# A change to a kernel

A Trainium2 kernel in Tile for eight cores. Each change is traced through the code before it is run; then its result is given, and at the end why.

## The inputs

From the reference program:

~~~python
D_MODEL = 2048
BATCH = 1
SEQ = 256
DEPTH = 2
POOL_WIDTH = D_MODEL // 2
POOL_WINDOWS = (2, 4, 8, 16)
POOL_GROUP = POOL_WIDTH // len(POOL_WINDOWS)
HEAD_DIM = 128
N_HEADS = (D_MODEL - POOL_WIDTH) // HEAD_DIM
N_KV = 2
GROUP_SIZE = N_HEADS // N_KV
ATT_WIDTH = N_HEADS * HEAD_DIM
KV_WIDTH = N_KV * HEAD_DIM
CMP_LEN = 32
CMP_STRIDE = 16
SLC_LEN = 64
SLC_TOPK = 16
WIN = 512
Q_BLOCK = 128
SLC_Q_CHUNK = 32
D_FF = -(-8 * D_MODEL // (3 * 256)) * 256
IN_COLS = POOL_WIDTH + ATT_WIDTH + 6 * KV_WIDTH + 3 * N_HEADS
NORM_EPS = 1e-6
NEG_INF = -1e30
FORCE_BONUS = 1e3
kernel_name = "hymba_pool_nsa_alibi_adaln_block"
_drawn_inputs = setup_float32
def setup_float32(seed: int = 0) -> dict:
    key = jax.random.key(0)
    ks = jax.random.split(key, 17)
    f32 = jnp.float32
    nrm = lambda k, shape, s: jax.random.normal(k, shape, f32) * s
    L = DEPTH
    return {
        "x": nrm(ks[0], (BATCH, SEQ, D_MODEL), 1.0),
        "c": nrm(ks[1], (BATCH, D_MODEL), 1.0),
        "w_ada": nrm(ks[2], (L, D_MODEL, 6 * D_MODEL), 0.5 * D_MODEL ** -0.5),
        "b_ada": nrm(ks[3], (L, 6 * D_MODEL), 0.02),
        "norm_g": 1.0 + nrm(ks[4], (L, 2, D_MODEL), 0.05),
        "w_in": nrm(ks[5], (L, D_MODEL, IN_COLS), D_MODEL ** -0.5),
        "q_gain": 1.0 + nrm(ks[6], (L, HEAD_DIM), 0.05),
        "k_gain": 1.0 + nrm(ks[7], (L, 3, HEAD_DIM), 0.05),
        "pe_cmp": nrm(ks[8], (L, 2, CMP_LEN, HEAD_DIM), 0.5),
        "w_cmp1": nrm(ks[9], (L, 2, CMP_LEN * HEAD_DIM, HEAD_DIM), (CMP_LEN * HEAD_DIM) ** -0.5),
        "w_cmp2": nrm(ks[10], (L, 2, HEAD_DIM, HEAD_DIM), HEAD_DIM ** -0.5),
        "w_pool": nrm(ks[11], (L, len(POOL_WINDOWS), POOL_GROUP, POOL_GROUP), POOL_GROUP ** -0.5),
        "pool_scale": 1.0 + nrm(ks[12], (L, POOL_WIDTH), 0.05),
        "w_out": nrm(ks[13], (L, D_MODEL, D_MODEL), D_MODEL ** -0.5),
        "w_gate_up": nrm(ks[14], (L, D_MODEL, 2 * D_FF), D_MODEL ** -0.5),
        "w_down": nrm(ks[15], (L, D_FF, D_MODEL), D_FF ** -0.5),
    }
def setup_float32(seed=0):
    import zlib
    import numpy as np
    out = dict(_drawn_inputs(seed))
    spreads = {}
    factors = {'q_gain': 8.0, 'k_gain': 8.0, 'pool_scale': 4.175}
    for name, (base, spread) in spreads.items():
        noise = np.random.default_rng([zlib.crc32(name.encode()), seed]).standard_normal(out[name].shape)
        drawn = base * np.exp(spread * noise) if base else spread * noise
        out[name] = __import__('jax').numpy.asarray(drawn.astype(out[name].dtype))
    for name, factor in factors.items():
        out[name] = (out[name] * factor).astype(out[name].dtype)
    return out
def setup_inputs():
    return {k: jnp.asarray(v).astype(jnp.bfloat16) for k, v in setup_float32(0).items()}
~~~

## The kernel

This version passes the check below. Parts that the changes do not touch are left out, as marked.

~~~python
import numpy as np
import ml_dtypes
import concourse.bass as bass
from concourse import mybir
ALL = ("core_a", "core_b", "hbm")
AF = mybir.ActivationFunctionType
OP = mybir.AluOpType
AX = mybir.AxisListType
BF = mybir.dt.bfloat16
F32 = mybir.dt.float32
GROUPS = [list(range(8))]
T, D, L = 256, 2048, 2
# ... lines 13 to 15 left out
BLOCKS = [[0], [1]]
# ... lines 17 to 28 left out
def _tables():
# ... lines 30 to 47 left out
    cols = np.zeros((8, 128, 16), np.float32)
# ... lines 49 to 61 left out
    return alibi.astype(ml_dtypes.bfloat16), pool.astype(ml_dtypes.bfloat16), cols
def kernel(tc, ins, outs):
# ... lines 64 to 68 left out
    cols_d = nc.inline_tensor(cols_np, name="cols_tab")
    ident_d = nc.inline_tensor(np.eye(128, dtype=np.float32), name="ident_tab")
    identb_d = nc.inline_tensor(np.eye(128, dtype=ml_dtypes.bfloat16), name="identb_tab")
    SYNC = mybir.DependencyInfo(mybir.DependencyClass.Sync, mybir.DependencyReason.DATA)
    stream = []
    def wdma(out_ap, in_ap, cost=1.0):
        d = nc.sync.dma_start(out=out_ap, in_=in_ap)
        n = 2 * cost
        for e in out_ap.shape:
            n *= e
        after = 0
        for prev, pn in reversed(stream):
            if after + n > WINDOW_BYTES:
                tc.add_manual_dep(d.ins, prev.ins.name, SYNC, reason="weight stream window")
                break
            after += pn
        stream.append((d, n))
        return d
    pid = nc.sync.partition_id()
    rr = pid % 4
    gg = pid // 4
    vpid = nc.vector.partition_id()
    cst = tc.sbuf_pool(name="cst", bufs=1)
    wp = tc.sbuf_pool(name="wp", bufs=1)
    ap_ = tc.sbuf_pool(name="act", bufs=1)
    ps_acc = tc.psum_pool(name="ps_acc", bufs=4)
    ps_sm = tc.psum_pool(name="ps_sm", bufs=4)
    with cst as cst, wp as wp, ap_ as act, ps_acc as ps_acc, ps_sm as ps_sm:
        def acc(shape, dt=F32):
            return ps_acc.tile(shape, dt, name="acc", tag="acc")
# ... lines 99 to 124 stand in the diff
        def load_ada(l, j):
            t = wp.tile([128, 16, 256], BF, name=f"ada{j}", tag=f"ada{j % 3}")
            src = ins["w_ada"][l, :, bass.ds(pid * 256 + j * 2048, 256)].rearrange("(k p) n -> p k n", p=128)
# ... lines 128 to 158 stand in the diff
            wdma(wo[:, 0:8], src[:, 0:8])
            wdma(wo[:, 8:16], src[:, 8:16])
            W[l]["o"] = wo
        def load_gu(l):
            ts = []
            for k4 in range(4):
                t = wp.tile([128, 4, 2, 768], BF, name=f"w_gu{k4}")
                for k in range(4):
                    kk = k4 * 4 + k
                    s = ins["w_gate_up"][l, kk * 128 : (kk + 1) * 128, :].rearrange("p (s c n) -> p s c n", s=2, c=8)
                    wdma(t[:, k, :, 0:FF], s[:, :, bass.ds(pid, 1), :].rearrange("p s c n -> p s (c n)"))
                ts.append(t)
# ... lines 171 to 178 stand in the diff
                src = ins["w_down"][l, 0:640, q * 512 : q * 512 + 512].rearrange("(k p) n -> p k n", p=128)
                wdma(t[:, 0:3], src[:, 0:3])
# ... lines 181 to 188 stand in the diff
                for i in range(L):
                    wdma(
                        pe_raw[32 * i : 32 * i + 32, :],
                        ins["pe_cmp"][i, 0].rearrange("l (h d) -> l h d", h=2)[:, bass.ds(rr % 2, 1), :].rearrange("l h d -> l (h d)"),
# ... lines 193 to 203 stand in the diff
            load_ada(l, 4)
            load_gu(l)
            load_ada(l, 5)
            load_down(l)
        vps = small([128, 58], BF)
        nc.tensor.transpose(vps[:], vr[:], identb[0:58, 0:58])
        vc = cst.tile([128, 58], F32, name="vc")
        nc.vector.tensor_copy(vc[:], vps[:])
        th = cst.tile([128, 16], F32, name="cth")
        nc.scalar.activation(th[:], vc[:, 0:16], AF.Tanh, scale=0.5)
        cs = cst.tile([128, 16], F32, name="cs")
        nc.vector.scalar_tensor_tensor(out=cs[:], in0=th[:], scalar=1.0, in1=vc[:, 0:16], op0=OP.add, op1=OP.mult)
        cond = cst.tile([128, 16], BF, name="cond")
        nc.vector.tensor_scalar(out=cond[:], in0=cs[:], scalar1=0.5, scalar2=None, op0=OP.mult)
        qg = cst.tile([128, 2], F32, name="qg")
        nc.vector.tensor_scalar(out=qg[:], in0=vc[:, 48:50], scalar1=128.0**-0.5, scalar2=None, op0=OP.mult)
        mg = cst.tile([128, 2], F32, name="mg")
        for l in range(L):
            k = 50 + 3 * l
            nc.vector.tensor_scalar(out=mg[:, l : l + 1], in0=vc[:, k + 1 : k + 2], scalar1=cols[:, 1:2], scalar2=cols[:, 3:4], op0=OP.mult, op1=OP.add)
# ... lines 224 to 233 stand in the diff
                nc.tensor.transpose(xps[:, ft, tt * 128 : tt * 128 + 128], xa[:, tt, ft * 128 : ft * 128 + 128], identb[:])
        X = []
        for b, blk in enumerate(BLOCKS):
            n = 128 * len(blk)
            xt = act.tile([128, 2, n], F32, name=f"x{b}_0")
            nc.vector.tensor_copy(xt[:], xps[:, :, blk[0] * 128 : blk[0] * 128 + n])
            X.append(xt)
        MOD = [dict() for _ in range(L)]
        def ada(l, j):
            w = W[l]["ada", j]
            p = small([128, 2])
            for ft in range(2):
                for k in range(16):
                    nc.tensor.matmul(p[:, ft : ft + 1], lhsT=w[:, k, ft * 128 : ft * 128 + 128], rhs=cond[:, k : k + 1], start=k == 0, stop=k == 15)
            m = cst.tile([128, 2], F32, name=f"mod{l}_{j}")
            c0 = 16 + 12 * l + 2 * j
            nc.vector.tensor_tensor(out=m[:], in0=p[:], in1=vc[:, c0 : c0 + 2], op=OP.add)
            if j in (1, 4):
                g0 = 40 + 4 * l + (0 if j == 1 else 2)
                nc.vector.scalar_tensor_tensor(out=m[:], in0=m[:], scalar=1.0, in1=vc[:, g0 : g0 + 2], op0=OP.add, op1=OP.mult)
            if j == 5:
                nc.vector.tensor_scalar(out=m[:], in0=m[:], scalar1=0.5, scalar2=None, op0=OP.mult)
            MOD[l][j] = m
# ... lines 257 to 267 left out
        def rsq(p, m, scale, expo, nm):
# ... lines 269 to 274 left out
        def bcast(r, blk_n, nm, psum=None):
# ... lines 276 to 279 left out
        def norm_send(l, b, which):
            nb = len(BLOCKS[b])
            n = 128 * nb
            xt = X[b]
            w = 2 * (n + 1)
            wt = w + 2 * nb
            snd = act.tile([128, wt], BF, name=f"snd{b}")
            sv = snd[:, 0:w].rearrange("p (f n) -> p f n", f=2)
            gp, sh = MOD[l][1 if which == 0 else 4], MOD[l][0 if which == 0 else 3]
            sq = act.tile([128, 2, n], BF, name=f"xsq{b}")
            nc.scalar.activation(sq[:], xt[:], AF.Square)
            p = small([128, nb])
            for i in range(nb):
                for ft in range(2):
                    nc.tensor.matmul(p[:, i : i + 1], lhsT=sq[:, ft, i * 128 : i * 128 + 128], rhs=ones[:], start=ft == 0, stop=ft == 1)
            for ft in range(2):
                nc.vector.tensor_scalar(out=sv[:, ft, 0:n], in0=xt[:, ft, :], scalar1=gp[:, ft : ft + 1], scalar2=None, op0=OP.mult)
            nc.vector.tensor_copy(sv[:, :, n : n + 1], sh[:].rearrange("p (f o) -> p f o", o=1))
            nc.vector.tensor_copy(snd[:, w:wt].bitcast(F32), p[:])
            rcv = act.tile([128, 8, wt], BF, name=f"rcv{which}_{b}", tag=f"rcv_{b}")
            gather(rcv[:], snd[:])
            R[b] = rcv
        def rstd(b, which):
            nb = len(BLOCKS[b])
            n = 128 * nb
            rcv = R[b]
            w = 2 * (n + 1)
            ss = act.tile([128, nb], F32, name=f"ss{b}")
            nc.vector.tensor_reduce(out=ss[:], in_=rcv[:, :, w : w + 2 * nb].bitcast(F32).rearrange("p r t -> p t r"), axis=AX.X, op=OP.add)
            r = rsq(ss[:], nb, 1.0 / D, cols[:, 6 : 6 + nb], f"x{b}")
            yield
            bp = bcast(r, nb, "x")
            bc = act.tile([128, n], F32, name=f"rbc{which}_{b}", tag=f"rbc_{b}")
            nc.scalar.copy(bc[:], bp[:])
# ... lines 314 to 317 left out
        def proj_mm(b, lhs, m):
            n = 128 * len(BLOCKS[b])
# ... lines 320 to 323 left out
        def proj_ev(b, p, m, nm):
            n = 128 * len(BLOCKS[b])
            bias = act.tile([128, 1], F32, name=f"{nm}_b{b}")
            nc.vector.tensor_copy(bias[0:m], p[0:m, n : n + 1])
            t = act.tile([128, n], F32, name=f"{nm}_t{b}", tag=f"{dict(u0='hg', u1='mn').get(nm, nm)}_t{b}")
            nc.vector.tensor_tensor(out=t[0:m], in0=p[0:m, 0:n], in1=BC[b][0:m, :], op=OP.mult)
            return t, bias
        def headnorm(t, bias, b, gain, expo, dst, nm):
            nb = len(BLOCKS[b])
# ... lines 333 to 338 stand in the diff
            r = rsq(p[:], nb, 1.0 / 128, expo, f"{nm}{b}")
            m = act.tile([128, n], F32, name=f"{nm}_m{b}", tag=f"hn_m{b}")
            nc.vector.tensor_scalar(out=m[:], in0=t[:], scalar1=bias[:], scalar2=None, op0=OP.add)
            yield
# ... lines 343 to 348 stand in the diff
            t = act.tile([128, 1], F32, name="hidpe")
            nc.vector.tensor_copy(t[:], p[:])
            KV[l]["hidpe"] = t
        KV = [dict() for _ in range(L)]
        R, BC = {}, {}
        def dims(b):
            n = 128 * len(BLOCKS[b])
            if len(BLOCKS) == 1:
                return n, 0, 15
            return (n, 0, 7) if b == 0 else (n, 7, 15)
        def kv_stage(l, b):
            n, jl, jh = dims(b)
            nb = n // 128
            t0 = BLOCKS[b][0] * 128
            nj = jh - jl
            kvw = n + 32
            kch = KV[l]["kch"]
            snd = act.tile([128, kvw], BF, name=f"kvs{b}")
            if 2 * nj < 32:
                nc.gpsimd.memset(snd[:, n + 2 * nj : kvw], 0.0)
            rs = rstd(b, 0)
            next(rs)
            ph = proj_mm(b, lambda k: W[l]["hg"][:, k, :], 88)
# ... lines 372 to 388 stand in the diff
            gr = act.tile([128, n], F32, name=f"gr{b}")
            nc.vector.tensor_scalar(out=gr[64:88, :], in0=t[64:88, :], scalar1=bias[64:88], scalar2=None, op0=OP.add)
            yield
            for _ in hn:
                pass
            rk = act.tile([128, 8, kvw], BF, name=f"rkv{b}")
            gather(rk[:], snd[:])
            KV[l]["rk", b] = rk
            gp = small([128, nb, 3])
            for i in range(nb):
                nc.tensor.matmul(gp[:, i, :], lhsT=gr[64:88, i * 128 : i * 128 + 128], rhs=cols[64:88, 8:11], start=True, stop=True)
            gt = act.tile([128, nb, 3], F32, name=f"gt{b}")
            nc.scalar.activation(gt[:], gp[:], AF.Tanh, scale=0.5)
            gates = act.tile([128, nb, 3], F32, name=f"gates{b}")
            nc.vector.tensor_scalar(out=gates[:], in0=gt[:], scalar1=1.0, scalar2=0.5, op0=OP.add, op1=OP.mult)
            if BLOCKS[b][0] == 0:
                nc.vector.tensor_scalar(out=gates[:, 0, 0:1], in0=gates[:, 0, 0:1], scalar1=cols[:, 4:5], scalar2=None, op0=OP.mult)
            KV[l]["gates", b] = gates
        def qu_stage(l, b):
            nb = len(BLOCKS[b])
            n = 128 * nb
            s2 = act.tile([128, 2 * n], BF, name=f"s2_{b}")
            KV[l]["s2", b] = s2
            pq = proj_mm(b, lambda k: W[l]["q"][:, k, :], 128)
            tq, bq = proj_ev(b, pq, 128, "q")
# ... lines 414 to 425 stand in the diff
            tu, bu = proj_ev(b, pu1, 128, "u1")
            nc.scalar.activation(uT[:, 1, :], tu[:], AF.Identity, bias=bu[:])
            yield
            zp = small([128, nb, 128])
            for i in range(nb):
                for ct in range(2):
                    nc.tensor.matmul(zp[:, i, :], lhsT=uT[:, ct, i * 128 : i * 128 + 128], rhs=W[l]["pl"][:, ct, :], start=ct == 0, stop=ct == 1)
            z = act.tile([128, nb, 128], BF, name=f"z{b}")
            nc.scalar.copy(z[:], zp[:])
            KV[l]["z", b] = z
            yield
            pp = small([128, n])
            for i, tt in enumerate(BLOCKS[b]):
# ... lines 439 to 445 left out
            nc.vector.tensor_scalar(out=s2[:, 0:n], in0=pp[:], scalar1=vc[:, 56 + l : 57 + l], scalar2=None, op0=OP.mult)
        def zfind(l, tt):
            for b, blk in enumerate(BLOCKS):
                if tt in blk:
                    return KV[l]["z", b][:, blk.index(tt), :]
        def kfind(l, kt):
            for b, blk in enumerate(BLOCKS):
                if kt in blk:
                    return KV[l]["kv", b], KV[l]["v", b], blk.index(kt)
        def attend(l, b):
            n, jl, jh = dims(b)
            nj = jh - jl
            nb = n // 128
            s2, gates, qT, kcT = KV[l]["s2", b], KV[l]["gates", b], KV[l]["qT", b], KV[l]["kcT"]
            rk = KV[l]["rk", b]
            kv = act.tile([128, 4, n + 32], BF, name=f"kvg{b}")
            nc.vector.tensor_copy(
                kv[:].bitcast(mybir.dt.uint16), rk[:].bitcast(mybir.dt.uint16)[:, bass.ds((vpid // 4) * 4, 4), :]
            )
# ... lines 465 to 470 stand in the diff
                sp = acc([128, 2, nk * 128])
                SP[i] = sp
                for s in range(2):
                    nc.tensor.matmul(sp[:, s, :], lhsT=identb[:], rhs=alibi[:, tt, 0 : nk * 128], start=True, stop=False)
                    for kt in range(nk):
                        kk, _, ki = kfind(l, kt)
                        nc.tensor.matmul(
                            sp[:, s, kt * 128 : kt * 128 + 128],
                            lhsT=qT[:, i * 128 : i * 128 + 128],
                            rhs=kk[:, 2 * s, ki * 128 : ki * 128 + 128],
# ... lines 481 to 493 stand in the diff
                nc.vector.tensor_reduce(out=NM[i][:, 1:3], in_=SP[i][:], axis=AX.X, op=OP.max, negate=True)
            yield
            vps_ = small([128, nb, 2, 128], BF)
            for i in range(nb):
                for s in range(2):
                    nc.tensor.transpose(vps_[:, i, s, :], kv[:, 1 + 2 * s, i * 128 : i * 128 + 128], identb[:])
            kp = small([128, nj])
            nc.tensor.matmul(kp[:], lhsT=W[l]["c2"][:, 0, :], rhs=hb[:, 0, :], start=True, stop=True)
            ksq = act.tile([128, nj], BF, name=f"ksq{b}")
            nc.scalar.activation(ksq[:], kp[:], AF.Square)
            kf = act.tile([128, nj], F32, name=f"kf{b}")
            nc.vector.tensor_copy(kf[:], kp[:])
            vp = small([nj, 128])
            nc.tensor.matmul(vp[:], lhsT=hb[:, 1, :], rhs=W[l]["c2"][:, 1, :], start=True, stop=True)
            for i, tt in enumerate(BLOCKS[b]):
# ... lines 509 to 514 left out
            vcm = act.tile([nj, 128], BF, name=f"vcm{b}")
            nc.vector.tensor_copy(vcm[:], vp[:])
            KV[l]["cmp"].append((vcm, jl, jh))
            yield
            ss_ = small([nj, 1])
            nc.tensor.matmul(ss_[:], lhsT=ksq[:], rhs=ones[:], start=True, stop=True)
            r = rsq(ss_[:], 1, 1.0 / 128, cols[0:nj, 6:7], f"kc{b}")
            yield
            bp = small([128, nj])
            nc.tensor.matmul(bp[:], lhsT=r[:].to_broadcast([nj, 128]), rhs=ident[0:nj, 0:nj], start=True, stop=True)
            nc.vector.scalar_tensor_tensor(out=kcT[:, jl:jh], in0=kf[:], scalar=vc[:, 50 + 3 * l : 51 + 3 * l], in1=bp[:], op0=OP.mult, op1=OP.mult)
            for i, tt in enumerate(BLOCKS[b]):
                nk = tt + 1
                njt = 7 if (len(BLOCKS) == 2 and b == 0) else 15
                cmps = KV[l]["cmp"][: (1 if njt == 7 else None)]
                P, sm, nm = PP[i], SM[i], NM[i]
# ... lines 531 to 549 left out
                for ci, (_, a0, a1) in enumerate(cmps):
                    nc.tensor.transpose(tp[0 : a1 - a0, 2 * nk + ci, :], Pc[:, a0:a1], identb[:])
# ... lines 552 to 554 left out
                for ci, (_, a0, a1) in enumerate(cmps):
                    nc.scalar.copy(PTc[0 : a1 - a0, ci, :], tp[0 : a1 - a0, 2 * nk + ci, :])
                yield
                op_ = small([128, 128])
                first = True
                for s in range(2):
                    for kt in range(nk):
                        _, vv, vi = kfind(l, kt)
                        nc.tensor.matmul(op_[:], lhsT=vv[:, vi, s, :], rhs=PT[:, s * nk + kt, :], start=first, stop=False)
                        first = False
                for ci, (vcm_, a0, a1) in enumerate(cmps):
                    nc.tensor.matmul(op_[:], lhsT=vcm_[:], rhs=PTc[0 : a1 - a0, ci, :], start=False, stop=ci == len(cmps) - 1)
                nc.scalar.copy(s2[:, n + i * 128 : n + i * 128 + 128], op_[:])
            rc = act.tile([128, 8, 2 * n], BF, name=f"rc2_{b}", tag=f"b8_{b}")
            gather(rc[:], s2[:])
            KV[l]["rc", b] = rc
        def out_stage(l, b):
            n = 128 * len(BLOCKS[b])
            rc = KV[l]["rc", b]
            p = acc([128, 2, n])
            for ft in range(2):
                for s in range(2):
                    for r in range(8):
                        nc.tensor.matmul(
                            p[:, ft, :],
                            lhsT=W[l]["o"][:, s * 8 + r, ft * 128 : ft * 128 + 128],
                            rhs=rc[:, r, s * n : s * n + n],
                            start=s == 0 and r == 0,
                            stop=s == 1 and r == 7,
                        )
            xn = act.tile([128, 2, n], F32, name=f"x{b}_1")
            g1 = MOD[l][2]
# ... lines 587 to 601 stand in the diff
            for i in range(6):
                p = acc([128, 2, n + 1])
                m = 128 if i < 5 else 64
                for h in range(2 if i < 5 else 1):
                    for k in range(16):
                        g = gu[k // 4]
                        lhs = g[:, k % 4, h, i * 128 : i * 128 + 128] if i < 5 else g[:, k % 4, 0, 640:768]
                        nc.tensor.matmul(p[:, h, :], lhsT=lhs, rhs=ktile(R[b], k, n), start=k == 0, stop=k == 15)
                if i == 0:
                    for _ in rs:
                        pass
                bc = BC[b]
                bb = act.tile([128, 3], F32, name=f"gub{b}", tag=f"gub{b}_{i % 2}")
                gs = act.tile([128, 2, n], F32, name=f"gs{b}", tag=f"gs{b}_{i % 2}")
                if i < 5:
                    nc.vector.tensor_copy(bb[:, 0:2], p[:, :, n])
                    nc.vector.tensor_tensor(out=gs[:], in0=p[:, :, 0:n], in1=bc[:].rearrange("p (o n) -> p o n", o=1).to_broadcast([128, 2, n]), op=OP.mult)
                else:
                    nc.vector.tensor_copy(bb[0:m, 0:1], p[0:m, 0, n : n + 1])
                    nc.vector.tensor_copy(bb[0:m, 1:2], p[64 : 64 + m, 0, n : n + 1])
                    nc.vector.tensor_tensor(out=gs[0:m, 0, :], in0=p[0:m, 0, 0:n], in1=bc[0:m, :], op=OP.mult)
                    nc.vector.tensor_tensor(out=gs[0:m, 1, :], in0=p[64 : 64 + m, 0, 0:n], in1=bc[64 : 64 + m, :], op=OP.mult)
                nc.vector.tensor_scalar(out=bb[0:m, 2:3], in0=bb[0:m, 0:1], scalar1=0.5, scalar2=None, op0=OP.mult)
                th = act.tile([128, n], F32, name=f"th{b}", tag=f"th{b}_{i % 2}")
# ... lines 626 to 631 stand in the diff
                nc.vector.scalar_tensor_tensor(out=A[0:m, i, :], in0=gs[0:m, 1, :], scalar=bb[0:m, 1:2], in1=p1[0:m], op0=OP.add, op1=OP.mult)
        def down_stage(l, b):
            n = 128 * len(BLOCKS[b])
            A = KV[l]["A", b]
            snd = act.tile([128, 8, 2 * n], BF, name=f"ys{b}", tag=f"b8_{b}")
            d, last = W[l]["d"]
            for s in range(8):
                p = acc([128, 2 * n])
                for ft in range(2):
                    for k in range(6):
                        c0 = s * 256 + ft * 128
                        lhs = d[c0 // 512][:, k, c0 % 512 : c0 % 512 + 128] if k < 5 else last[:, c0 : c0 + 128]
                        nc.tensor.matmul(p[:, ft * n : ft * n + n], lhsT=lhs, rhs=A[:, k, :], start=k == 0, stop=k == 5)
                if s % 2:
                    nc.scalar.copy(snd[:, s, :], p[:])
                else:
                    nc.vector.tensor_copy(snd[:, s, :], p[:])
                if s % 2:
                    yield
            rc = act.tile([128, 8, 2 * n], BF, name=f"yr{b}")
            alltoall(rc[:], snd[:])
            KV[l]["yr", b] = rc
        def sum_stage(l, b):
            n = 128 * len(BLOCKS[b])
            rc = KV[l]["yr", b]
            p = acc([128, 2 * n])
            for r in range(8):
                nc.tensor.matmul(p[:], lhsT=identb[:], rhs=rc[:, r, :], start=r == 0, stop=r == 7)
            xn = act.tile([128, 2, n], F32, name=f"x{b}_0")
            g2 = MOD[l][5]
            for ft in range(2):
                nc.vector.scalar_tensor_tensor(
                    out=xn[:, ft, :], in0=p[:, ft * n : ft * n + n], scalar=g2[:, ft : ft + 1], in1=X[b][:, ft, :], op0=OP.mult, op1=OP.add
                )
            X[b] = xn
        def final(b):
            nb = len(BLOCKS[b])
            snd = act.tile([128, nb, 256], BF, name=f"fs{b}", tag=f"b8_{b}")
            for i in range(nb):
                p = small([128, 256])
                for ft in range(2):
                    nc.tensor.transpose(p[:, ft * 128 : ft * 128 + 128], X[b][:, ft, i * 128 : i * 128 + 128], ident[:])
                nc.vector.tensor_copy(snd[:, i, :], p[:])
            rc = act.tile([128, 8, nb * 256], BF, name=f"fr{b}", tag=f"yr{b}")
            gather(rc[:], snd[:].rearrange("p t f -> p (t f)"))
            FIN[b] = rc
        FIN = {}
        def store(b):
            for i, tt in enumerate(BLOCKS[b]):
                eng = nc.sync if b % 2 == 0 else nc.scalar
                eng.dma_start(
                    out=out[0, tt * 128 : tt * 128 + 128, :].rearrange("p (r f) -> p r f", r=8),
                    in_=FIN[b][:, :, i * 256 : i * 256 + 256],
                )
# ... lines 686 to 748 stand in the diff
~~~

## The check

Each version is built for the chip and then run in the instruction-level simulator with its race detector on. The run must end, and the outputs must be finite and agree with the reference within bounds. A version can fail by a data race, a semaphore race, a deadlock, NaN or inf, wrong values, a read of memory that it has not written, or a refusal by the build. The simulator fills memory that was never written with NaN and refuses most reads of bytes that still belong to an earlier tile. Tile gives a tile its slot at its first write; tiles of one tag take their slots in the order in which the code first writes them, while other ready work may be reordered; a deadlock over slots is found when the kernel is built.

## Change 1, to the kernel above

~~~diff
--- before.py
+++ after.py
@@ -99,26 +99,27 @@
         def small(shape, dt=F32):
             return ps_sm.tile(shape, dt, name="smps", tag="smps")
         vr = cst.tile([58, 128], BF, name="vr")
+        cols = cst.tile([128, 16], F32, name="cols")
+        xa = cst.tile([128, 2, 256], BF, name="xa")
+        identb = cst.tile([128, 128], BF, name="identb")
+        ident = cst.tile([128, 128], F32, name="ident")
         nc.scalar.dma_start(out=vr[0:16, :], in_=ins["c"].rearrange("o (k p) -> (o k) p", p=128))
-        identb = cst.tile([128, 128], BF, name="identb")
-        nc.sync.dma_start(out=identb[:], in_=identb_d[:, :])
-        xa = cst.tile([128, 2, 256], BF, name="xa")
-        nc.sync.dma_start(out=xa[:], in_=ins["x"][0].rearrange("(t p) f -> p t f", p=128))
-        ident = cst.tile([128, 128], F32, name="ident")
-        nc.sync.dma_start(out=ident[:], in_=ident_d[:, :])
-        for l in range(L):
-            nc.sync.dma_start(
-                out=vr[16 + 12 * l : 28 + 12 * l, :],
-                in_=ins["b_ada"][l : l + 1, :].rearrange("o (j c e) -> (o j) c e", j=6, c=8)[:, bass.ds(pid, 1), :].rearrange(
-                    "j c (f p) -> j (c f) p", p=128
-                ),
-            )
+        nc.scalar.dma_start(out=identb[:], in_=identb_d[:, :])
+        nc.scalar.dma_start(out=xa[:], in_=ins["x"][0].rearrange("(t p) f -> p t f", p=128))
+        nc.scalar.dma_start(out=ident[:], in_=ident_d[:, :])
         nc.scalar.dma_start(out=vr[40:48, :], in_=ins["norm_g"].rearrange("l i (f p) -> (l i f) p", p=128))
         nc.scalar.dma_start(out=vr[48:50, :], in_=ins["q_gain"][:, :])
         nc.scalar.dma_start(out=vr[50:56, :], in_=ins["k_gain"].rearrange("l i p -> (l i) p"))
         nc.scalar.dma_start(out=vr[56:58, :], in_=ins["pool_scale"][:, :])
-        cols = cst.tile([128, 16], F32, name="cols")
-        nc.sync.dma_start(out=cols[:], in_=cols_d[bass.ds(pid, 1)].rearrange("o p n -> p (o n)"))
+        def pid_loads():
+            for l in range(L):
+                nc.sync.dma_start(
+                    out=vr[16 + 12 * l : 28 + 12 * l, :],
+                    in_=ins["b_ada"][l : l + 1, :].rearrange("o (j c e) -> (o j) c e", j=6, c=8)[:, bass.ds(pid, 1), :].rearrange(
+                        "j c (f p) -> j (c f) p", p=128
+                    ),
+                )
+            nc.sync.dma_start(out=cols[:], in_=cols_d[bass.ds(pid, 1)].rearrange("o p n -> p (o n)"))
         ones = cst.tile([128, 1], BF, name="ones")
         nc.vector.memset(ones[:], 1.0)
         W = [dict() for _ in range(L)]
@@ -128,31 +129,32 @@
             for k0, k1 in ((0, 6), (6, 11), (11, 16)):
                 wdma(t[:, k0:k1], src[:, k0:k1])
             W[l]["ada", j] = t
-        def load_in(l):
-            w = ins["w_in"][l]
-            def col(o, n):
-                return w[:, bass.ds(o, n)].rearrange("(k p) n -> p k n", p=128)
+        def col(l, o, n):
+            return ins["w_in"][l][:, bass.ds(o, n)].rearrange("(k p) n -> p k n", p=128)
+        def load_kv(l):
             hg = wp.tile([128, 16, 88], BF, name="w_hg")
-            wdma(hg[:, :, 0:64], col((rr // 2) * 256 + gg * 128 + (rr % 2) * 64 + 2048, 64), 2.0)
-            wdma(hg[:, :, 64:88], w[:, 3584:3608].rearrange("(k p) n -> p k n", p=128), 2.0)
+            wdma(hg[:, :, 0:64], col(l, (rr // 2) * 256 + gg * 128 + (rr % 2) * 64 + 2048, 64), 2.0)
+            wdma(hg[:, :, 64:88], ins["w_in"][l][:, 3584:3608].rearrange("(k p) n -> p k n", p=128), 2.0)
             mn = wp.tile([128, 16, 128], BF, name="w_mn")
             for h in (0, 8):
-                wdma(mn[:, h : h + 8], col(rr * 256 + gg * 128 + 2560, 128)[:, h : h + 8], 2.0)
+                wdma(mn[:, h : h + 8], col(l, rr * 256 + gg * 128 + 2560, 128)[:, h : h + 8], 2.0)
+            c1 = wp.tile([64, 32, 128], BF, name="w_c1")
+            c1s = ins["w_cmp1"][l, 0].rearrange("(l h d) n -> h d l n", l=32, h=2)[bass.ds(rr % 2, 1)].rearrange("h d l n -> d (h l) n")
+            for h in (0, 16):
+                wdma(c1[:, h : h + 16], c1s[:, h : h + 16], 2.0)
+            W[l].update(hg=hg, mn=mn, c1=c1)
+        def load_qu(l):
             wq = wp.tile([128, 16, 128], BF, name="w_q")
             for h in (0, 8):
-                wdma(wq[:, h : h + 8], col(pid * 128 + 1024, 128)[:, h : h + 8], 2.0)
+                wdma(wq[:, h : h + 8], col(l, pid * 128 + 1024, 128)[:, h : h + 8], 2.0)
             wu = wp.tile([128, 16, 256], BF, name="w_u")
-            wdma(wu[:, 0:8], col((pid // 2) * 256, 256)[:, 0:8])
-            wdma(wu[:, 8:16], col((pid // 2) * 256, 256)[:, 8:16])
-            W[l].update(hg=hg, mn=mn, q=wq, u=wu)
-        def load_cmp(l):
-            c1 = wp.tile([64, 32, 128], BF, name="w_c1")
-            wdma(c1[:], ins["w_cmp1"][l, 0].rearrange("(l h d) n -> h d l n", l=32, h=2)[bass.ds(rr % 2, 1)].rearrange("h d l n -> d (h l) n"))
+            wdma(wu[:, 0:8], col(l, (pid // 2) * 256, 256)[:, 0:8])
+            wdma(wu[:, 8:16], col(l, (pid // 2) * 256, 256)[:, 8:16])
             c2 = wp.tile([128, 2, 128], BF, name="w_c2")
             wdma(c2[:], ins["w_cmp2"][l].rearrange("i p n -> p i n"))
             wpl = wp.tile([128, 2, 128], BF, name="w_pl")
             wdma(wpl[:], ins["w_pool"][l, 0].rearrange("(k p) n -> p k n", p=128))
-            W[l].update(c1=c1, c2=c2, pl=wpl)
+            W[l].update(q=wq, u=wu, c2=c2, pl=wpl)
         def load_out(l):
             wo = wp.tile([128, 16, 256], BF, name="w_o")
             src = ins["w_out"][l].rearrange("(k p) n -> p k n", p=128)
@@ -171,8 +173,6 @@
             W[l]["gu"] = ts
         def load_down(l):
             ts = []
-            last = wp.tile([128, 2048], BF, name="w_dl")
-            nc.gpsimd.memset(last[64:128, :], 0.0)
             wdma(last[0:64, :], ins["w_down"][l, 640:704, :])
             for q in range(4):
                 t = wp.tile([128, 5, 512], BF, name=f"w_d{q}")
@@ -181,8 +181,16 @@
                 wdma(t[:, 3:5], src[:, 3:5])
                 ts.append(t)
             W[l]["d"] = (ts, last)
+        last = cst.tile([128, 2048], BF, name="w_dl")
+        AT = []
+        for b, blk in enumerate(BLOCKS):
+            AT.append(cst.tile([128, 6, 128 * len(blk)], BF, name=f"A{b}"))
+            nc.gpsimd.memset(AT[b][64:128, 5, :], 0.0)
+        nc.gpsimd.memset(last[64:128, :], 0.0)
         for l in range(L):
             load_ada(l, 0)
+            if l == 0:
+                pid_loads()
             load_ada(l, 1)
             if l == 0:
                 pe_raw = cst.tile([64, 64], BF, name="pe_raw")
@@ -193,11 +201,11 @@
                     )
                 alibi = cst.tile([128, 2, 272], BF, name="alibi")
                 ptab = cst.tile([128, 3, 128], BF, name="ptab")
-            load_in(l)
+            load_kv(l)
+            load_qu(l)
             if l == 0:
                 wdma(alibi[:], alibi_d[bass.ds(pid, 1)].rearrange("o p t n -> p (o t) n"))
                 wdma(ptab[:], pool_d[bass.ds(pid // 2, 1)].rearrange("o p t n -> p (o t) n"))
-            load_cmp(l)
             load_ada(l, 2)
             load_out(l)
             load_ada(l, 3)
@@ -224,10 +232,7 @@
             nc.vector.scalar_tensor_tensor(
                 out=mg[:, l : l + 1], in0=vc[:, k + 2 : k + 3], scalar=cols[:, 2:3], in1=mg[:, l : l + 1], op0=OP.mult, op1=OP.add
             )
-        peps = small([64, 64], BF)
-        nc.tensor.transpose(peps[:], pe_raw[:], identb[0:64, 0:64])
         peT = cst.tile([64, 64], BF, name="peT")
-        nc.vector.tensor_copy(peT[:], peps[:])
         xps = small([128, 2, 256], BF)
         for tt in range(2):
             for ft in range(2):
@@ -333,6 +338,7 @@
             n = 128 * nb
             sq = act.tile([128, n], BF, name=f"{nm}_sq{b}")
             nc.scalar.activation(sq[:], t[:], AF.Square, bias=bias[:])
+            yield
             p = small([128, nb])
             for i in range(nb):
                 nc.tensor.matmul(p[:, i : i + 1], lhsT=sq[:, i * 128 : i * 128 + 128], rhs=ones[:], start=True, stop=True)
@@ -343,6 +349,10 @@
             bp = bcast(r, nb, nm)
             nc.vector.scalar_tensor_tensor(out=dst, in0=m[:], scalar=gain, in1=bp[:], op0=OP.mult, op1=OP.mult)
         def pe_bias(l):
+            if l == 0:
+                peps = small([64, 64], BF)
+                nc.tensor.transpose(peps[:], pe_raw[:], identb[0:64, 0:64])
+                nc.vector.tensor_copy(peT[:], peps[:])
             p = small([128, 1])
             for i in range(32):
                 nc.tensor.matmul(p[:], lhsT=W[l]["c1"][:, i, :], rhs=peT[:, 32 * l + i : 32 * l + i + 1], start=i == 0, stop=i == 31)
@@ -372,17 +382,20 @@
             pm = proj_mm(b, lambda k: W[l]["mn"][:, k, :], 128)
             for _ in rs:
                 pass
+            tm, bm = proj_ev(b, pm, 128, "mn")
+            hn = headnorm(tm, bm, b, mg[:, l : l + 1], expo2[:, 0:nb], snd[:, 0:n], "mn")
+            next(hn)
             t, bias = proj_ev(b, ph, 88, "hg")
             nc.scalar.activation(kch[:, t0 : t0 + n], t[0:64, :], AF.Identity, bias=bias[0:64])
-            tm, bm = proj_ev(b, pm, 128, "mn")
-            hn = headnorm(tm, bm, b, mg[:, l : l + 1], expo2[:, 0:nb], snd[:, 0:n], "mn")
-            yield
+            yield
+            next(hn)
+            if KV[l].get("hidpe") is None:
+                pe_bias(l)
             hp = small([128, nj])
             for i in range(32):
                 nc.tensor.matmul(
                     hp[:], lhsT=W[l]["c1"][:, i, :], rhs=kch[:, i + 16 * jl : i + 16 * (jh - 1) + 1 : 16], start=i == 0, stop=i == 31
                 )
-            next(hn)
             nc.vector.tensor_scalar(
                 out=snd[:, n : n + 2 * nj].bitcast(F32), in0=hp[:], scalar1=KV[l]["hidpe"][:], scalar2=0.5, op0=OP.add, op1=OP.mult
             )
@@ -414,12 +427,14 @@
             qT = act.tile([128, n], BF, name=f"qT{b}")
             KV[l]["qT", b] = qT
             hn = headnorm(tq, bq, b, qg[:, l : l + 1], cols[:, 6 : 6 + nb], qT[:], "q")
+            next(hn)
+            yield
             pu0 = proj_mm(b, lambda k: W[l]["u"][:, k, 0:128], 128)
             next(hn)
-            yield
             uT = act.tile([128, 2, n], BF, name=f"uT{b}")
             tu, bu = proj_ev(b, pu0, 128, "u0")
             nc.scalar.activation(uT[:, 0, :], tu[:], AF.Identity, bias=bu[:])
+            yield
             pu1 = proj_mm(b, lambda k: W[l]["u"][:, k, 128:256], 128)
             for _ in hn:
                 pass
@@ -465,6 +480,13 @@
             KV[l]["kv", b] = kv
             v = act.tile([128, nb, 2, 128], BF, name=f"v{b}")
             KV[l]["v", b] = v
+            hv = kv[:, :, n : n + 2 * nj].bitcast(F32)
+            hs = act.tile([128, 2, nj], F32, name=f"hs{b}")
+            nc.vector.tensor_tensor(out=hs[:], in0=hv[:, 0:4:2, :], in1=hv[:, 1:4:2, :], op=OP.add)
+            th = act.tile([128, 2, nj], F32, name=f"hth{b}")
+            nc.scalar.activation(th[:], hs[:], AF.Tanh)
+            hb = act.tile([128, 2, nj], BF, name=f"hb{b}")
+            nc.vector.scalar_tensor_tensor(out=hb[:], in0=th[:], scalar=1.0, in1=hs[:], op0=OP.add, op1=OP.mult)
             SP = {}
             for i, tt in enumerate(BLOCKS[b]):
                 nk = tt + 1
@@ -481,13 +503,6 @@
                             start=False,
                             stop=kt == nk - 1,
                         )
-            hv = kv[:, :, n : n + 2 * nj].bitcast(F32)
-            hs = act.tile([128, 2, nj], F32, name=f"hs{b}")
-            nc.vector.tensor_tensor(out=hs[:], in0=hv[:, 0:4:2, :], in1=hv[:, 1:4:2, :], op=OP.add)
-            th = act.tile([128, 2, nj], F32, name=f"hth{b}")
-            nc.scalar.activation(th[:], hs[:], AF.Tanh)
-            hb = act.tile([128, 2, nj], BF, name=f"hb{b}")
-            nc.vector.scalar_tensor_tensor(out=hb[:], in0=th[:], scalar=1.0, in1=hs[:], op0=OP.add, op1=OP.mult)
             NM, SM, PP = {}, {}, {}
             for i, tt in enumerate(BLOCKS[b]):
                 NM[i] = act.tile([128, 3], F32, name=f"nm{tt}")
@@ -587,15 +602,13 @@
             for ft in range(2):
                 nc.vector.scalar_tensor_tensor(out=xn[:, ft, :], in0=p[:, ft, :], scalar=g1[:, ft : ft + 1], in1=X[b][:, ft, :], op0=OP.mult, op1=OP.add)
             X[b] = xn
-        def tails(l):
-            for q in range(4):
-                t = W[l]["gu"][q]
-                nc.gpsimd.tensor_copy(t[:, :, 0, 704:768], t[:, :, 1, 640:704])
+        def tails(l, q):
+            t = W[l]["gu"][q]
+            nc.scalar.copy(t[:, :, 0, 704:768], t[:, :, 1, 640:704])
         def gu_stage(l, b):
             n = 128 * len(BLOCKS[b])
-            A = act.tile([128, 6, n], BF, name=f"A{b}")
+            A = AT[b]
             KV[l]["A", b] = A
-            nc.gpsimd.memset(A[64:128, 5, :], 0.0)
             gu = W[l]["gu"]
             rs = rstd(b, 1)
             next(rs)
@@ -626,6 +639,8 @@
                 nc.scalar.activation(th[0:m], gs[0:m, 0, :], AF.Tanh, scale=0.5, bias=bb[0:m, 2:3])
                 gb = act.tile([128, n], F32, name=f"gb{b}", tag=f"gb{b}_{i % 2}")
                 nc.scalar.activation(gb[0:m], gs[0:m, 0, :], AF.Identity, bias=bb[0:m, 0:1])
+                if b == 0 and i < 4:
+                    tails(l, i)
                 yield
                 p1 = act.tile([128, n], F32, name=f"p1{b}", tag=f"p1{b}_{i % 2}")
                 nc.vector.scalar_tensor_tensor(out=p1[0:m], in0=th[0:m], scalar=1.0, in1=gb[0:m], op0=OP.add, op1=OP.mult)
@@ -686,63 +701,72 @@
         expo2 = cst.tile([128, 2], F32, name="expo2")
         for i in range(2):
             nc.vector.tensor_copy(expo2[:, i : i + 1], cols[:, 0:1])
-        def run(g):
-            for _ in g:
-                pass
-        def weave(*gens):
-            live = list(gens)
-            while live:
-                for g in list(live):
+        def run(g, n=1000):
+            for _ in range(n):
+                try:
+                    next(g)
+                except StopIteration:
+                    return
+        def go(seq, **gens):
+            for w in seq.split():
+                if w[0] in "0123456789":
+                    ada(int(w[0]), int(w[1]))
+                elif w in gens and callable(gens[w]):
+                    gens[w]()
+                else:
                     try:
-                        next(g)
+                        next(gens[w])
                     except StopIteration:
-                        live.remove(g)
-        def steps(*fns):
-            for f in fns:
-                f()
-                yield
+                        pass
+            for g in gens.values():
+                if not callable(g):
+                    run(g)
         E = mybir.EngineType
-        with tc.manual_schedule(engines={E.PE, E.DVE, E.Activation}):
+        with tc.manual_schedule(engines={E.PE, E.DVE, E.Activation, E.Pool}):
             ada(0, 0)
             ada(0, 1)
             norm_send(0, 0, 0)
             norm_send(0, 1, 0)
-            pe_bias(0)
+            G = {}
             for l in range(L):
                 KV[l]["kch"] = act.tile([64, 256], BF, name="kch")
                 KV[l]["kcT"] = act.tile([128, 16], BF, name="kcT")
                 KV[l]["cmp"] = []
-                weave(kv_stage(l, 0), kv_stage(l, 1))
-                weave(qu_stage(l, 0), qu_stage(l, 1))
-                weave(attend(l, 0), steps(lambda: ada(l, 2)), attend(l, 1))
-                ada(l, 3)
-                ada(l, 4)
-                out_stage(l, 0)
-                norm_send(l, 0, 1)
-                out_stage(l, 1)
-                norm_send(l, 1, 1)
-                tails(l)
-                run(gu_stage(l, 0))
-                ada(l, 5)
-                run(gu_stage(l, 1))
-                run(down_stage(l, 0))
-                g = down_stage(l, 1)
-                next(g)
-                next(g)
+                A = dict(kA=kv_stage(l, 0), qA=qu_stage(l, 0), aA=attend(l, 0))
+                B = dict(kB=kv_stage(l, 1), qB=qu_stage(l, 1), aB=attend(l, 1))
+                F = dict(
+                    oA=lambda: (out_stage(l, 0), norm_send(l, 0, 1)),
+                    oB=lambda: (out_stage(l, 1), norm_send(l, 1, 1)),
+                )
+                FA = dict(gA=gu_stage(l, 0), dA=down_stage(l, 0))
+                if l == 0:
+                    go(
+                        "kA kB kA kB kA kB qA qB qA qB qA qB qA qB qA qB "
+                        "02 aA aA aB aA aB aA aB aA aB aA aB aB 03 04 oA oB "
+                        "gA gA gA gA gA gA gA 05 dA dA dA dA dA",
+                        **A, **B, **F, **FA,
+                    )
+                else:
+                    go(
+                        "kA qA dP kA qA kA dP dP dP dP dP qA qA qA 12 aA aA 13 aA sP aA aA aA "
+                        "kB qB kB qB kB 14 oA qB qB qB gA aB gA aB gA aB gA aB gA aB gA aB gA "
+                        "dA dA oB dA dA dA 15",
+                        **A, **B, **F, **FA, dP=G["dB"], sP=lambda: (sum_stage(0, 1), norm_send(1, 1, 0)),
+                    )
+                gB = gu_stage(l, 1)
+                G["dB"] = down_stage(l, 1)
                 if l + 1 < L:
-                    ada(l + 1, 0)
-                    ada(l + 1, 1)
+                    go(
+                        "10 gB gB gB 11 gB sA gB gB gB",
+                        gB=gB, sA=lambda: (sum_stage(0, 0), norm_send(1, 0, 0)),
+                    )
                     pe_bias(l + 1)
-                sum_stage(l, 0)
-                if l + 1 < L:
-                    norm_send(l + 1, 0, 0)
                 else:
-                    final(0)
-                run(g)
-                sum_stage(l, 1)
-                if l + 1 < L:
-                    norm_send(l + 1, 1, 0)
-                else:
+                    go(
+                        "gB gB gB gB sA gB gB gB dB",
+                        gB=gB, sA=lambda: (sum_stage(l, 0), final(0)), dB=G["dB"],
+                    )
+                    sum_stage(l, 1)
                     final(1)
             store(0)
             store(1)
~~~

### Trace

1. The diff, hunk by hunk.
   - Constants: `cols`, `xa`, `identb`, `ident` are declared early; three loads move to the scalar queue; `pid_loads()` holds the `vr` rows 16:40 and the `cols` load.
   - Loads: `load_in`/`load_cmp` become `load_kv` (`w_hg`, `w_mn`, `w_c1` in two halves) and `load_qu`.
   - `last` and `AT[b]` move to `cst`, each zeroed once.
   - `peps`, its transpose and the copy into `peT` move into `pe_bias`.
   - `headnorm` gains a `yield` after Square.
   - `kv_stage`, `qu_stage`: `next(hn)` calls and yields move. `pe_bias` is called in `kv_stage` when `hidpe` is missing.
   - `attend`: the `hs`/`th`/`hb` block moves ahead of the scores.
   - `tails(l, q)` runs on ScalarE inside `gu_stage`; the `A` memset goes.
   - The driver: `go` with order strings; Pool joins the manual engines; layer 1 interleaves block 0, all of layer 0's `dB`, and block 1.

2. Is every row of `vr` and `cols` written before use? `pid_loads()` is called at `l == 0` inside the load loop, which precedes the `vps` transpose and `mg`. Rows 0:16, 16:28, 28:40, 40:48, 48:50, 50:56 and 56:58 cover 58. This closes.

3. Does the once-zeroed `last` survive two layers? `wdma(last[0:64, :], ...)` touches rows 0:64 only, and the memset rows 64:128 only. For `AT`, `A[0:m, i, :]` at i = 5 has m = 64, so rows 64:128 of plane 5 stay zero. Layer 1's load of `last` comes after layer 0's `dB` reads, an ordinary write-after-read on one tile. Both closed.

4. Are the tail columns ready for i = 5? `nc.scalar.copy(t[:, :, 0, 704:768], t[:, :, 1, 640:704])` runs at `b == 0 and i < 4`, so q = 0..3 at i = 0..3. The first reader is `g[:, k % 4, 0, 640:768]` at i = 5 of block 0. The source lies inside the loaded 0:704. Block 1's `gu_stage` comes later in both layers. The operands are SBUF bf16 on ScalarE, which is legal.

5. Do the order strings match the generators? `kv_stage` has two yields of its own, so three calls; `qu_stage` has four, so five; `gu_stage` has six, so seven; `down_stage` yields at s = 1, 3, 5, 7, so five. Layer 0 gives three `kA`, five `qA`, seven `gA`, five `dA`. Layer 1 gives three `kA`, five `qA`, and six `dP`, whose sixth meets StopIteration and is ignored. `go` finishes leftovers. The counts hold. `attend` has a yield possibly in left-out lines; six calls are given each time.

6. Does the weight stream wait on a slot released too late? With tag `ada{j % 3}`, ada(1,5) takes the slot of ada(1,2), consumed at "12". Only `w_d*` and `last` follow it in the stream, needed at layer 1's `dA`, which is after "12". `w_c1` of layer 1 waits for `kB` of layer 0, and `pe_bias(1)` runs after that. No cycle here.

7. Do the PSUM tags hold tiles across the new yields? `proj_ev` evacuates in the step that fills `pm`, `pq`, `pu0` or `pu1`. `p` in `headnorm` goes into `rsq` before the yield. `ss_`, `zp` and `op_` are read in their own step. `SP[i]` does cross steps, but at most both blocks' are live, of 4 `acc` slots. No fault shows here.

8. Do `act` tags, one slot each (`bufs=1`), survive the interleave? The shared tags are `hg_t{b}` (hg, u0), `mn_t{b}` (mn, u1) and `hn_m{b}` (headnorm of mn and of q). In layer 0 the string is "kA kB kA kB kA kB qA ...", so every `kv_stage` ends before any `qu_stage` starts, and the three tags are used in turn.

9. Layer 1 starts "kA qA dP kA qA kA". Running it by hand for block 0:
   - kA, step 1: `hn = headnorm(tm, ...)`, `next(hn)` runs Square and stops at the new yield; `t` (hg) is formed; yield.
   - qA, step 1: `tq`, `next(hn)` runs Square for q; yield.
   - dP: two column groups of the previous layer's down projection.
   - kA, step 2: `next(hn)` runs `p`, `rsq`, and `m = act.tile([128, n], F32, name=f"{nm}_m{b}", tag=f"hn_m{b}")`, written by a VectorE `tensor_scalar`; then it stops at the second yield. `mn_m0` now holds the only slot of `hn_m0`. `gr` reads the hg `t`; yield.
   - qA, step 2: `pu0`, then `next(hn)` runs the same lines for q. `q_m0` is first written by a VectorE `tensor_scalar` into tag `hn_m0`.
   - kA, step 3: `for _ in hn: pass` runs `bcast` and `scalar_tensor_tensor(out=dst, in0=m[:], ...)`, the last read of `mn_m0`, on VectorE.

10. Can the q write get a slot? It needs the release of `mn_m0`, which depends on its reader in kA step 3. That reader is a VectorE instruction issued after the q write. Is the order on VectorE free to change? The loop lies in `with tc.manual_schedule(engines={E.PE, E.DVE, E.Activation, E.Pool})`, so VectorE keeps the order of the code; the Trainium skill's PSUM page also describes that engine's queue as strict FIFO. The write waits for a read behind it on the same queue.

11. Does some line give `hn_m0` two slots? `ap_ = tc.sbuf_pool(name="act", bufs=1)` and the `act.tile` call passes only name and tag. Does `mn`'s read happen earlier? The only read of `m` follows the second yield of `headnorm`, and between kA's second `next(hn)` and its third call `kv_stage` does not touch `hn`. So the cycle stands. The other shared tags: u0's `hg_t0` in qA step 2 follows `gr`'s read in kA step 2, and u1's `mn_t0` comes in qA step 3 after kA has ended; both are fine.

12. Block 1 repeats it: "kB qB kB qB kB" writes `q_m1` before the read of `mn_m1`.

13. Remaining places. In `attend`, `hs`/`hb` read `kv` after its copy, and `hb`'s uses follow. `sP` needs `dP` finished, and six calls precede it. `norm_send(1, 1, 0)` reuses `rcv_1` after layer 0's `gB`. Nothing fails before step 9's cycle.

14. Weighing: the cycle on `hn_m0` follows from the fixed order and one slot, on every schedule, and a slot cycle is found when the kernel is built. It would be met before any numeric or race question. The forecast is a deadlock in layer 1's start.

Verdict before the run: it deadlocks (chance of passing: 4 in 100).

### Result

The version deadlocked.

~~~text
concourse.bass_interp.DeadlockException: Deadlock detected!
Tile ada3_257 (needed by I-258, InstDMACopy from kernel.py::75) is waiting for a slot of tag 'ada0' of pool 'wp' (bufs=1); all of that tag's slots are held by ada0_223.
If the tiles on a line above must be live at the same time, raise bufs= for their tag or give some of them another tag.
Core 0, ins I-259, InstDMACopy from kernel.py::75 deadlocked waiting for instruction I-258, InstDMACopy from kernel.py::75 to start in instruction I-259
Core 0, ins I-260, InstDMACopy from kernel.py::75 deadlocked waiting for instruction I-259, InstDMACopy from kernel.py::75 to start in instruction I-260
Core 0, ins I-266, InstDMACopy from kernel.py::75 deadlocked waiting for instruction I-264, InstDMACopy from kernels/tile_own_8f2be951
~~~

## Trying a fix

The ids fit layer 1: ada0_223 is its j = 0 tile, ada3_257 its j = 3 tile, I-258 to I-260 that tile's three loads. The slot frees at ada(1, 0), "10", which PE reaches after layer 0's "dA". Both load_down calls precede all compute, so with one `last` in `cst` layer 0's k = 5 matmuls read what layer 1 loads, behind I-258 in the stream. The move of `last` closed this cycle; step 3 had that order wrong. Each layer needs its own tile. A 64-row tile in `wp` with a 64-row product needs neither padding, a Pool memset nor a second 4 KiB region. The cut I-266 line, waiting for I-264, is the queue behind. Separately, the cycle of steps 9 to 12 on hn_m0 and hn_m1 is mended by adding the bias in place.

~~~diff
--- before.py
+++ after.py
@@ -174,5 +174,6 @@
         def load_down(l):
             ts = []
-            wdma(last[0:64, :], ins["w_down"][l, 640:704, :])
+            last = wp.tile([64, 2048], BF, name="w_dl")
+            wdma(last[:], ins["w_down"][l, 640:704, :])
             for q in range(4):
                 t = wp.tile([128, 5, 512], BF, name=f"w_d{q}")
@@ -182,10 +183,8 @@
                 ts.append(t)
             W[l]["d"] = (ts, last)
-        last = cst.tile([128, 2048], BF, name="w_dl")
         AT = []
         for b, blk in enumerate(BLOCKS):
             AT.append(cst.tile([128, 6, 128 * len(blk)], BF, name=f"A{b}"))
             nc.gpsimd.memset(AT[b][64:128, 5, :], 0.0)
-        nc.gpsimd.memset(last[64:128, :], 0.0)
         for l in range(L):
             load_ada(l, 0)
@@ -344,9 +343,8 @@
                 nc.tensor.matmul(p[:, i : i + 1], lhsT=sq[:, i * 128 : i * 128 + 128], rhs=ones[:], start=True, stop=True)
             r = rsq(p[:], nb, 1.0 / 128, expo, f"{nm}{b}")
-            m = act.tile([128, n], F32, name=f"{nm}_m{b}", tag=f"hn_m{b}")
-            nc.vector.tensor_scalar(out=m[:], in0=t[:], scalar1=bias[:], scalar2=None, op0=OP.add)
+            nc.vector.tensor_scalar(out=t[:], in0=t[:], scalar1=bias[:], scalar2=None, op0=OP.add)
             yield
             bp = bcast(r, nb, nm)
-            nc.vector.scalar_tensor_tensor(out=dst, in0=m[:], scalar=gain, in1=bp[:], op0=OP.mult, op1=OP.mult)
+            nc.vector.scalar_tensor_tensor(out=dst, in0=t[:], scalar=gain, in1=bp[:], op0=OP.mult, op1=OP.mult)
         def pe_bias(l):
             if l == 0:
@@ -657,5 +655,5 @@
                         c0 = s * 256 + ft * 128
                         lhs = d[c0 // 512][:, k, c0 % 512 : c0 % 512 + 128] if k < 5 else last[:, c0 : c0 + 128]
-                        nc.tensor.matmul(p[:, ft * n : ft * n + n], lhsT=lhs, rhs=A[:, k, :], start=k == 0, stop=k == 5)
+                        nc.tensor.matmul(p[:, ft * n : ft * n + n], lhsT=lhs, rhs=A[0 : (128 if k < 5 else 64), k, :], start=k == 0, stop=k == 5)
                 if s % 2:
                     nc.scalar.copy(snd[:, s, :], p[:])
~~~

Layer 0's down projection now waits only for its own load, and layer 1's `w_dl` waits for the last `dP`, as `w_d*` do. The 64-row product drops only zero terms. Without `hn_m`, the normalised t stays live longer, but u1 writes `mn_t` only after the third kv step. No region is added. The remaining risk is another slot or collective order in left-out lines, hidden until now; it weighs moderately. Chance of passing: 77 in 100.

The patched version passed the check.

The run confirms that the two mends together, the per-layer tile and the bias added in place, remove the deadlock for the check; neither ran alone, and not on a chip. It is a cure: each layer reads its own rows. The change's once-zeroed `last` is given up, and the `AT[b][64:128, 5, :]` memset, now unread, could go. The forecast's "waits for the last `dP`, as `w_d*` do" is false: `w_dl` frees at the fourth of six `dP`, and `w_d0` to `w_d3` one by one over the first four.

## Why change 1 failed

A read depends on the writes to the bytes it reads that stand before it in code order, whichever layer they serve; this comes from the code and Tile's dependency tracking. Before the change, `load_down` made a fresh tile per layer, so that layer 0's reads never met layer 1's load. For `hn_m{b}` the rule is the trace's own: one slot on a fixed queue needs the old tile's last read before the next write.

On a chip. The build stops while the instructions are being ordered, so no program exists and nothing reaches a chip.

The trace in hindsight. The forecast of a deadlock was right, by a wrong cause: steps 9 to 11 rested it on `hn_m0`, which the message does not name.

Step 3 is false: "Layer 1's load of `last` comes after layer 0's `dB` reads". Both loads are written in the load loop, before any read.

Step 6 is false where it has `last` "needed at layer 1's `dA`" and finds "No cycle here". Layer 0's `dA` also waits for that write. The step tested ada(1,5) against ada(1,2), but not ada(1,3) against ada(1,0).

Step 13 is false where it says "Nothing fails before step 9's cycle": layer 0's `dA` stands ahead of layer 1's first `kA` and already cannot finish. Step 14's place, "layer 1's start", is therefore wrong as well.

Step 8's list of shared `act` tags is incomplete, since `rcv_{b}`, `rbc_{b}` and `b8_{b}` are shared too; the result does not turn on them.

The cycle of steps 9 to 12 stands in the printed lines as a likely second deadlock. The patched version drops its tag, but no run had that cycle alone, so the runs do not settle it.

To carry over. When a per-layer tile that a load helper creates is hoisted to one shared tile, check whether a later layer's load is written before an earlier layer's read: if so, that read depends on that load too, and the load's queue may wait on slots that only work after the read releases.
